# A change to a kernel

A Trainium2 kernel in raw Bass. Each change is traced through the code before it is run; then its result is given, and at the end why.

## The inputs

From the reference program:

~~~python
D_MODEL = 1024
BATCH = 1
SEQ = 512
DEPTH = 1
DEC_BATCH = 8
DEC_SEQ = 4
PAST_LEN = 2048
PAGE_SIZE = 128
HEAD_DIM = 64
NSA_HEADS = 8
NSA_KV_HEADS = 2
NSA_REP = NSA_HEADS // NSA_KV_HEADS
CMP_STRIDE = 16
CMP_BLOCK = 2 * CMP_STRIDE
CMP_HIDDEN = 2 * HEAD_DIM
SEL_BLOCK = 64
SEL_TOPN = 16
NSA_WINDOW = 512
NSA_QBLOCK = 64
DIL_HEADS = 4
DIL_CONFIGS = ((128, 1), (512, 4), (2048, 16))
N_DIL = 3
DIL_QBLOCK = 128
ROPE_THETA = 500000.0
ROPE_DIM = HEAD_DIM // 4
N_GROUPS = 4
EXPERTS_PER_GROUP = 8
N_EXPERTS = N_GROUPS * EXPERTS_PER_GROUP
EXPERT_TOPK = 2
EXPERT_FF = 256
MOE_BLOCK = 128
RMS_EPS = 1e-6
NSA_Q_DIM = NSA_HEADS * HEAD_DIM
NSA_KV_DIM = NSA_KV_HEADS * HEAD_DIM
DIL_DIM = DIL_HEADS * HEAD_DIM
SPLIT_POINTS = (NSA_Q_DIM,
                NSA_Q_DIM + 6 * NSA_KV_DIM,
                NSA_Q_DIM + 6 * NSA_KV_DIM + 3 * NSA_HEADS,
                NSA_Q_DIM + 6 * NSA_KV_DIM + 3 * NSA_HEADS + 3 * N_DIL * DIL_DIM)
~~~

The reference program's inputs, by name, type and shape:

~~~text
x_prompt: float32 [1, 512, 1024]
x_sample: float32 [8, 4, 1024]
cache_nsa_paged: float32 [1, 160, 128, 4, 2, 64]
cache_nsa_win: float32 [1, 8, 512, 2, 2, 64]
cache_dil_w128: float32 [1, 8, 128, 2, 4, 64]
cache_dil_w512: float32 [1, 8, 512, 2, 4, 64]
cache_dil_w2048: float32 [1, 8, 2048, 2, 4, 64]
page_table: int32 [8, 16]
norm_mix: float32 [1, 1024]
w_in: float32 [1, 1024, 5656]
cmp_pe_k: float32 [1, 32, 64]
cmp_w1_k: float32 [1, 2048, 128]
cmp_w2_k: float32 [1, 128, 64]
cmp_pe_v: float32 [1, 32, 64]
cmp_w1_v: float32 [1, 2048, 128]
cmp_w2_v: float32 [1, 128, 64]
w_branch_nsa: float32 [1, 512, 1024]
w_branch_dil: float32 [1, 256, 1024]
w_out: float32 [1, 1024, 1024]
norm_ffn: float32 [1, 1024]
router_grp_w: float32 [1, 1024, 4]
router_grp_b: float32 [1, 4]
router_exp_w: float32 [1, 1024, 32]
router_exp_b: float32 [1, 32]
expert_w_up: float32 [1, 32, 1024, 512]
expert_w_down: float32 [1, 32, 256, 1024]
norm_final: float32 [1024]
~~~

## The kernel

This version passes the check below. Parts that the changes do not touch are left out, as marked.

~~~python
import concourse.bass as bass
from concourse import mybir
from contextlib import ExitStack
import numpy as np
F32, I32, BF16 = mybir.dt.float32, mybir.dt.int32, mybir.dt.bfloat16
ALU, ACT, AX = mybir.AluOpType, mybir.ActivationFunctionType, mybir.AxisListType
P = 128
D = 1024
KD = D // P
TP, BS, SS = 512, 8, 4
TS = BS * SS
T = TP + TS
NT = TP // P
ROWS = [P] * NT + [TS]
HD, NH, KVH, REP = 64, 8, 2, 4
DH = 4
# ... lines 17 to 20 left out
QD, KVD, GD, DD = NH * HD, KVH * HD, 3 * NH, DH * HD
C_KV = QD
C_GATE = QD + 6 * KVD
C_DIL = C_GATE + GD
C_MRG = C_DIL + 9 * DD
C_KC, C_VC, C_KS, C_VS, C_KW, C_VW = (C_KV + i * KVD for i in range(6))
# ... lines 27 to 45 left out
SCALE = HD ** -0.5
# ... lines 47 to 61 left out
def col_q(g):
    return C_DIL + g * 3 * DD
# ... lines 64 to 67 left out
class Link:
    def __init__(self, eng, sem, base=None):
        self.eng, self.sem, self.base, self.n = eng, sem, base, 0
    def __call__(self, ins):
        self.n += 1
        ins.then_inc(self.sem, 1)
        if self.base is None:
            self.eng.wait_ge(self.sem, self.n)
        else:
            self.eng.wait_ge(self.sem, self.base + self.n + CREDIT)
# ... lines 78 to 88 left out
def bc(ap, axis, shape):
    return ap.unsqueeze(axis).to_broadcast(shape)
class Program:
# ... lines 92 to 95 left out
    def sb(self, ctx, name, shape, dt=F32):
        return ctx.enter_context(self.nc.sbuf_tensor(name, shape, dt))
# ... lines 98 to 101 left out
    def ps(self, ctx, name, shape):
        return ctx.enter_context(self.nc.psum_tensor(name, shape, F32))
    def sem(self, name):
        self.used.append(self.nc.alloc_semaphore(name=name))
        return self.used[-1]
# ... lines 107 to 111 left out
            def _(sp):
                sp.nop()
# ... lines 114 to 119 left out
            def _(sp):
                for s in self.uncredited:
                    sp.sem_inc(s, CREDIT)
# ... lines 123 to 271 left out
                def _(pool):
                    beside["on_pool"](pool)
                    pool.wait_ge(s_mm[1], NT + 1 + CREDIT)
                    self.bias_steps[0](pool)
# ... lines 276 to 529 left out
                def _(pool):
                    for t in range(NT + 1):
                        m = ROWS[t]
                        rotate(pool, 0, 2 * t, t, rows[:m, t, C_KS:C_KS + 4 * KVD].rearrange(
                            "p (a x h d) -> p a x h d", a=2, x=2, d=HD)[:, :, 0])
                        pool.wait_ge(s_qc, t + 1 + CREDIT)
                        pool.nop(nofuse=True)
                        rotate(pool, 0, 2 * t + 1, t, qrot[:m, t, :].rearrange("p (a h d) -> p a h d", a=1, d=HD))
    def move_cache(self, sp, src, dst, b):
        src, dst = self.i[src][0], self.o[dst][0]
        w, row = src.shape[1], int(np.prod(src.shape[2:]))
# ... lines 541 to 564 left out
            def _(sp):
                load_x(sp, 0)
                sp.dma_start(gain, self.i["norm_mix"][0].partition_broadcast(P)).then_inc(s_gain, 16)
                load_first_half(sp, 0, s_wh)
                load_x(sp, 1)
                load_first_half(sp, 1, s_w[0])
            @block.scalar
            def _(act):
                act.dma_start(self.ident[:, :], self.c["ident"]).then_inc(s_id, 16)
                act.wait_ge(s_eps, 1)
                act.activation(self.ones[:, :], self.eps[:, :], ACT.Sqrt)
            @block.vector
            def _(dve):
                dve.memset(self.eps[:, :], EPS).then_inc(s_eps, 1)
                dve.memset(self.w2k[:, :, :], 0.0).then_inc(s_eps, 1)
# ... lines 580 to 635 left out
    def k(self, name, parts=P):
        a, n = K_AT[name]
        return self.ks[:parts, a:a + n]
# ... lines 639 to 644 left out
    def prompt_nsa(self, rows, qrot, kcT, vc, spare, oT):
        nc = self.nc
        NC = NCH_P - 1
        PAIRS = NH // 2
        U = 2 * NT
        N = PAIRS * U
        EX = 3
# ... lines 652 to 808 left out
                def _(sp):
                    sp.dma_start(self.ks[:, :], self.c["sample"]).then_inc(s_ks, 16)
                    sp.wait_ge(s_z, 1)
                    for i in range(NT):
                        sp.dma_start(vcz[32 * i:32 * i + NC, i, :], vc[:, :]).then_inc(s_vz, 16)
                    for c in range(PAIRS):
                        sp.wait_ge(s_s, U * c + 1)
                        for j in range(BS // PAIRS):
                            self.move_cache(sp, "cache_dil_w2048", "dil2048_sample", BS // PAIRS * c + j)
                    sp.wait_ge(s_ks, 16)
                    sp.wait_ge(self.s_rows_out, 16 * self.n_rows_out)
                @block.gpsimd
                def _(pool):
                    pool.memset(vcz[:, :, :], 0.0).then_inc(s_z, 1)
                    pool.memset(cx[:, :, :], 0.0).then_inc(s_z, 1)
                    for k in range(N):
                        n = step(k)[3]
                        pool.wait_ge(s_co, k + 1)
                        part = ex[:, k % EX, :, 0:n]
                        pool.tensor_tensor(part, part, bc(st[:, k % 8, 3, :], 2, [P, 2, n]), ALU.mult).then_inc(s_sc, 1)
# ... lines 829 to 952 left out
    def prompt_dilated(self, rows, qrot, spare, oT):
        nc = self.nc
        PAIRS = DH // 2
# ... lines 956 to 961 stand in the diff
            i, g = divmod(r, 3)
            kb = list(range(max(i - 1, 0), i + 1)) if g == 0 else list(range(i + 1))
            return c, i, g, kb, len(kb) * P
        with ExitStack() as s:
            kT = spare.rearrange("p (c g t) -> p c g t", c=PAIRS, g=3)
            ex = self.sb(s, "pd_exp", [P, EX, 2, TP])
# ... lines 968 to 973 stand in the diff
            S = [self.ps(s, f"pd_S{b}", [P, 2, 512]) for b in range(2)]
            PT = self.ps(s, "pd_PT", [P, 2, 512])
# ... lines 976 to 981 stand in the diff
            s_nm = self.sem("pd_negmax_ready")
            s_ex = self.sem("pd_exp_done")
# ... lines 984 to 990 left out
# ... lines 991 to 996 stand in the diff
                    for part in range(2):
                        self.load_cache(sp, "g1", 0, part)
                    for c in range(PAIRS):
                        sp.wait_ge(s_s, U * c + 1)
                        for j in range(BS // PAIRS):
                            for src, dst in (("cache_dil_w128", "dil128_sample"), ("cache_nsa_win", "nsa_win_sample")):
# ... lines 1003 to 1008 stand in the diff
                        part = ex[:, k % EX, :, 0:n]
                        pool.tensor_tensor(part, part, bc(st[:, k // 3 % 4, 4, g, :], 2, [P, 2, n]), ALU.mult).then_inc(s_sc, 1)
                @block.tensor
                def _(pe):
# ... lines 1013 to 1048 left out
                    def values(k):
# ... lines 1050 to 1055 left out
                        for a, b in enumerate(kb):
                            for hh in range(2):
                                v = col_q(g) + 2 * DD + c * P + hh * HD
                                ins = pe.matmul(O[u % 2][hh * HD:(hh + 1) * HD, :], rows[:, b, v:v + HD],
# ... lines 1060 to 1069 stand in the diff
                            turn_probs(k + 1)
# ... lines 1071 to 1075 left out
                def _(act):
                    def exps(k):
                        c, i, g, kb, n = step(k)
                        act.wait_ge(s_nm, k + 1)
                        if k >= EX:
                            act.wait_ge(s_t[1], k - EX + 1)
                        for hh in range(2):
                            ins = act.activation(ex[:, k % EX, hh, 0:n], S[k % 2][:, hh, 0:n], ACT.Exp,
                                                 bias=st[:, k // 3 % 4, 1, g, hh:hh + 1], scale=SCALE,
                                                 accum_out=st[:, k // 3 % 4, 2, g, hh:hh + 1])
                        ins.then_inc(s_ex, 1)
                    def group_factors(u):
                        act.wait_ge(s_df, u + 1)
                        d = st[:, u % 4, 3].rearrange("p g h -> p (g h)")
                        act.activation(d, d, ACT.Exp, scale=SCALE).then_inc(s_ed, 1)
                    def copy_pT(k):
                        n = step(k)[4]
                        act.wait_ge(s_t[1], k + 1)
# ... lines 1094 to 1099 stand in the diff
                    for k in range(-6, N):
                        if 0 <= k + 4 < N:
                            exps(k + 4)
                            if (k + 4) % 3 == 2:
                                group_factors((k + 4) // 3)
                        if k >= 0:
                            copy_pT(k)
# ... lines 1107 to 1112 stand in the diff
                    def maxima(k):
# ... lines 1114 to 1117 left out
                        dve.tensor_scalar(st[:, at, 1, g, :], st[:, at, 0, g, :], -SCALE, None, ALU.mult).then_inc(s_nm, 1)
                    def max_differences(u):
                        link(dve.tensor_reduce(zs[:, 0, :], st[:, u % 4, 0].rearrange("p g h -> p h g"), AX.X, ALU.max))
                        dve.tensor_tensor(st[:, u % 4, 3], st[:, u % 4, 0], bc(zs[:, 0, :], 1, [P, 3, 2]), ALU.subtract).then_inc(s_df, 1)
                    def weights(u):
# ... lines 1123 to 1128 left out
                        dve.tensor_tensor(weight, factor, bc(zs[:, 1, :], 1, [P, 3, 2]), ALU.mult).then_inc(s_co, 1)
# ... lines 1130 to 1135 left out
                    def copy_o(u):
# ... lines 1137 to 1142 stand in the diff
                    dve.wait_ge(self.s_pages, 8 * 16)
                    for h in range(2):
                        dve.tensor_scalar(ix[:, 1 + h, :], ix[:, 0, :], float(2 * PAGE // STRIDE),
                                          self.k("chunk_in_page")[:, h:h + 1], ALU.mult, ALU.add).then_inc(s_ix, 1)
                    for k in range(-6, N):
                        if 0 <= k + 5 < N:
                            maxima(k + 5)
                        if 0 <= k + 4 < N and (k + 4) % 3 == 2:
                            max_differences((k + 4) // 3)
# ... lines 1152 to 1156 left out
                            copy_o(k // 3 - 1)
# ... lines 1158 to 1164 stand in the diff
        self.s_sd = [{"g1": self.nc.alloc_semaphore(name=f"sd_{part}_g1_loaded")} for part in "kv"]
    def dilated_buffers(self):
        shapes = {"g0": [P, 4, 2 * DD], "g2": [P, 4, SS, 2 * DD], "w": [P, 4, 4, 2 * KVD]}
# ... lines 1168 to 1171 left out
        for kind, shape in shapes.items():
            for which, part in enumerate("kv"):
                self.s_sd[which][kind] = self.sem(f"sd_{part}_{kind}_loaded")
# ... lines 1175 to 1177 left out
        self.qTz = self.nc.alloc_sbuf_tensor_at("sd_qTz", [P, 2, 4, SS, P], F32, offset=self.qTz_at)
    def load_cache(self, sp, kind, i, part):
# ... lines 1180 to 1183 left out
        else:
            cols = slice(part * DD, (part + 1) * DD)
            cache = self.i[f"cache_dil_w{WINDOWS[int(kind[1])]}"][0].rearrange("b t k h d -> b t (k h d)")
        for b in range(4):
            src = cache[4 * i + b:4 * i + b + 1, :, cols]
            if kind == "g0":
                sp.dma_start(kv[:, b, cols], src.rearrange("o c x -> c (o x)")).then_inc(done, 16)
# ... lines 1191 to 1278 stand in the diff
            assert self.nc.sbuf_base == self.dilated_at
            self.sb(s, "sd_kv_place", [P, 4 * 2 * DD * (1 + SS) + 4 * 4 * 2 * KVD])
            kv0, kv1, kv2, kvw = self.sd_kv["g0"], self.sd_kv["g1"], self.sd_kv["g2"], self.sd_kv["w"]
            qTz = self.qTz
            kT = self.sb(s, "sd_kT", [P, 2, 4, 512])
            e = self.sb(s, "sd_scores", [P, 480])
            ew = self.sb(s, "sd_scores_win", [P, 544])
            pT0 = self.sb(s, "sd_pT0", [P, P])
            pTz = self.sb(s, "sd_pTz", [P, 2, SS, P])
            pTn = self.sb(s, "sd_pTn", [TS, 4, P])
# ... lines 1289 to 1310 stand in the diff
            s_om = self.sem("sd_o_masked")
# ... lines 1312 to 1315 left out
            def k_block(b, m, a):
                kind, ch, _ = GROUPS[m]
# ... lines 1318 to 1322 left out
            with self.nc.Block() as block:
                @block.sync
                def _(sp):
# ... lines 1326 to 1343 stand in the diff
                    self.gather_half(pool, 0)
                @block.tensor
                def _(pe):
                    def trans(n):
                        i, m = divmod(n, M)
                        kind, ch, w = GROUPS[m]
                        if ch == 0:
                            pe.wait_ge(self.s_sd[0][kind], 64 * i + 64)
                        for b in range(4):
                            if n > 0:
                                pe.wait_ge(s_ev[b % 2], 2 * n + b // 2 - 1)
                            for a in range(w):
                                ins = pe.transpose(tp[b][:, a * P:(a + 1) * P], k_block(b, m, a), self.ident[:, :])
                            ins.then_inc(s_tp, 1)
                    def new_scores(i):
                        if i > 0:
# ... lines 1360 to 1368 stand in the diff
                        for which in range(2):
# ... lines 1370 to 1381 left out
                        else:
                            g = int(kind[1])
                            pe.wait_ge(s_q, i + 1)
                            for j in range(SS):
                                for b, r0 in enumerate(quarter):
                                    ins = pe.matmul(Sd[r0, g * P:(g + 1) * P], qTz[:, i, 2 * (g - 1) + ch, j, r0],
# ... lines 1388 to 1400 stand in the diff
                        pe.transpose(tq[0:TS, 3 * P:4 * P], ew[:, 512:544], self.ident[:, :]).then_inc(s_tp2, 1)
# ... lines 1402 to 1427 left out
                    def turn_outputs(i):
                        pe.wait_ge(s_om, i + 1)
                        for ch in range(2):
# ... lines 1431 to 1444 stand in the diff
                        score(n)
# ... lines 1446 to 1451 stand in the diff
                def copies(eng, copy, which, n):
                    w = GROUPS[n % M][2] * P
                    if n >= 2:
                        eng.wait_ge(s_S, n - 1)
                    for b in (which, which + 2):
                        eng.wait_ge(s_tp, 4 * n + b + 1)
# ... lines 1458 to 1477 stand in the diff
                            copy_probs(0)
                    exps(1)
                    copy_probs(1)
                @block.vector
                def _(dve):
                    link = Link(dve, s_dc)
                    def rows_of_step(ap, j):
                        return ap.rearrange("p m (b y) -> p m b y", b=4)[:, :, :, j * DH:(j + 1) * DH]
                    def stage_queries(i):
# ... lines 1487 to 1508 stand in the diff
                        turned = Op[:, P:3 * P].rearrange("p (g r) -> p g r", g=2)
# ... lines 1510 to 1515 stand in the diff
                        dve.wait_ge(s_pv["w"], i + 1)
                        dve.tensor_scalar(self.o_win[:, i, :], Op[:, DD:DD + KVD], st[:, 7:8], None, ALU.mult)
                        link(dve.tensor_scalar(od[:, :], Op[:, 0:DD], st[:, 6:7], None, ALU.mult))
                        dve.tensor_tensor(od[:, :].rearrange("p (h d) -> p h d", h=DH), od[:, :].rearrange("p (h d) -> p h d", h=DH),
                                          bc(k("hm_d"), 2, [P, DH, HD]), ALU.mult).then_inc(s_om, 1)
                    def outputs_out(i):
# ... lines 1522 to 1531 stand in the diff
                            copy_probs(0)
                        if n == M + 2:
# ... lines 1534 to 1545 left out
    def sample_nsa(self, oT):
# ... lines 1547 to 1549 left out
        KEYS = PAST + TS
        HP = STRIDE // 2
        XR = 2
        PAIRS = BS // 2
        units, place = [], {}
        def add(kind, n, h, j=-1):
# ... lines 1556 to 1573 left out
        for kind, n, h, j in units[:last_tail]:
# ... lines 1575 to 1658 left out
                def _(sp):
                    last = BS - 1
                    g = 2 * last - 1
                    sp.wait_ge(s_tp, 2 * place["s", last - 1, 1] + 2)
                    sp.wait_ge(s_ar, x_units_to(place["v", last - 1, 1]) + 1)
                    sp.wait_ge(s_v, g + 1)
                    self.load_branch(sp, "nsa")
                    sp.wait_ge(s_mm, products_to(place["v", last, 1]))
                    self.load_branch(sp, "dil")
                    sp.wait_ge(s_mm, products_to(place["s", last, 1]))
                    self.load_gates(sp, 0)
# ... lines 1670 to 2016 left out
                        dve.tensor_tensor(S[r, PAST:KEYS], mc[r, 3 * P:3 * P + TS], k("new_mask")[r, (p // 2) * TS:(p // 2 + 1) * TS],
                                          ALU.add).then_inc(s_mr, 1)
# ... lines 2019 to 2184 left out
        rows = slice(half * KD // 2, (half + 1) * KD // 2)
# ... lines 2186 to 2191 left out
    def mix(self, oT, x2, gain, pr, wo, wu, wd, sq, lg, ms):
# ... lines 2193 to 2195 left out
        QT = D // 4
# ... lines 2197 to 2313 left out
                def _(pool):
                    pool.wait_ge(s_v, KD)
                    pool.memset(h2T[:, :, T:(NT + 1) * P], 0.0).then_inc(s_pad, 1)
                    pool.memset(self.ex_h[:, :, :], 0.0).then_inc(self.s_hz, 1)
                    pool.wait_ge(s_router, 80)
                    pool.tensor_copy(self.ones_earlier[:, :], self.rs[:, R_AT["ones"][0]:R_AT["ones"][0] + 2 * P]).then_inc(self.s_rb, 1)
# ... lines 2320 to 2428 left out
            def sb(name, shape, dt=F32):
                return self.sb(s, "rt_" + name, shape, dt)
# ... lines 2431 to 2446 left out
            both = sb("both", [P, NTT, NE], BF16)
# ... lines 2448 to 2928 left out
    masks = np.zeros((P, MASKS_WIDTH), np.float32)
# ... lines 2930 to 2947 left out
    g, step, rep = low // 16, low // 4 % 4, low % 4
# ... lines 2949 to 2957 left out
    tl = np.arange(2)[None, :, None]
# ... lines 2959 to 2995 left out
def decoder_layer(nc, ins, consts, outs):
    with ExitStack() as ctx:
# ... lines 2998 to 3005 left out
        p.ident = p.sb(ctx, "ident", [P, P])
# ... lines 3007 to 3025 left out
        p.qT_nsa = place_for(4 * P).rearrange("p (t j r) -> p t j r", t=2, j=2)
        p.newkT = place_for(8 * TS).rearrange("p (c t) -> p c t", c=8)
        p.vnew = place_for(2 * KVD + 3 * DD, TS)
        p.o_win = place_for(2 * KVD).rearrange("p (t c) -> p t c", t=2)
        p.gate_rows = p.sb(sample, "gate_rows", [P, 2, 3])
# ... lines 3031 to 3038 left out
        p.qT_dil = p.sb(dilated, "qT_dil", [P, 2, 6, P])
# ... lines 3040 to 3045 left out
        rows = p.sb(rows_life, "rows", [P, NT + 1, C_MRG])
        p.x_src = [ins["x_prompt"][0, t * P:(t + 1) * P, :] for t in range(NT)]
        p.x_src.append(ins["x_sample"].rearrange("b s d -> (b s) d"))
        QR = (NT + 1) * QD
# ... lines 3050 to 3052 left out
        qrot = place[:, 0:QR].rearrange("p (t c) -> p t c", c=QD)
# ... lines 3054 to 3056 left out
        with ExitStack() as source:
# ... lines 3058 to 3071 left out
            p.finish_rows(rows, qrot, pc_src, kcT[:, :], vc[:, :], hT, hT_rest, staged)
        p.prompt_nsa(rows, qrot, kcT, vc, spare, oT)
        p.early_cache()
# ... lines 3075 to 3081 stand in the diff
        p.sample_nsa(oT)
# ... lines 3083 to 3129 left out
    arrays, ins, consts, outs = {}, {}, {}, {}
# ... lines 3131 to 3133 left out
        ins[name] = nc.dram_tensor(f"in_{name}", a.shape, mybir.dt.from_np(a.dtype), kind="ExternalInput").ap()
# ... lines 3135 to 3143 left out
~~~

## The check

Each version is built for the chip and then run in the instruction-level simulator with its race detector on. The run must end, and the outputs must be finite and agree with the reference within bounds. A version can fail by a data race, a semaphore race, a deadlock, NaN or inf, wrong values, a read of memory that it has not written, or a refusal by the build. The simulator fills memory that was never written with NaN and refuses most reads of bytes that still belong to an earlier tile. The race detector takes semaphore waits and drains, with what follows from them, as order. Queue order serves between TensorE's matmuls and transposes, except in the row-tile case below; on another engine it does not order a compute instruction's write after an earlier compute instruction's read, whatever the distance. It also counts as data races, when nothing orders them, two engines on one PSUM bank and 32-partition quadrant, reads included; two matmuls from different row tiles of one tiling mode into one bank and quadrant; and two Pool instructions in which different Q7 cores both read or both write the same 16 partitions, the cores being counted from each operand's start partition. A wait on an engine's compute instruction covers its earlier compute instructions. Most reads of SBUF or PSUM bytes last written under another tensor's name are refused, padding included.

## Change 1, to the kernel above

~~~diff
--- before.py
+++ after.py
@@ -956,6 +956,7 @@
         U = 3 * NT
         N = PAIRS * U
         EX = 5
+        FIRST = N - 4
         ix = self.page_rows
         def step(k):
             c, r = divmod(k, U)
@@ -968,6 +969,7 @@
             pT = qrot[:, 0:NT, :].rearrange("p (u h) c -> p u h c", u=2)
             st = self.sb(s, "pd_stats", [P, 4, 5, 3, 2])
             zs = self.sb(s, "pd_sums", [P, 2, 2])
+            gate_row = self.sb(s, "sq_gates", [P, 2, GD])
             assert self.nc.sbuf_base <= self.g1_at
             def qT(c, g):
                 return rows[:, g, c * TP:(c + 1) * TP]
@@ -976,6 +978,10 @@
             OB = [self.ps(s, f"pd_O{b}", [P, 512]) for b in range(2)]
             O = [OB[b][:, 0:P] for b in range(2)]
             first = [(PT[:, 0, :], PT[:, 1, :]), (S[1][:, 0, :], S[1][:, 1, :]), (OB[0][:, :], OB[1][:, :])]
+            tn = S[0][:, 0, 0:8 * TS].rearrange("p (c t) -> p c t", c=8)
+            td = S[0][:, 1, 0:6 * TS].rearrange("p (c t) -> p c t", c=6)
+            nk = S[1][:, 0, 0:8 * TS].rearrange("p (c t) -> p c t", c=8)
+            gt = S[1][:, 1, 0:2 * GD].rearrange("p (t x) -> p t x", t=2)
             s_qk = self.sem("pd_qk_transposed")
             s_qc = [self.sem("pd_qT_copied"), self.sem("pd_kT_copied")]
             s_s = self.sem("pd_scores_ready")
@@ -991,6 +997,10 @@
             s_o = self.sem("pd_o_written")
             s_dc = self.sem("pd_dve_chain")
             s_ix = self.sem("page_rows_ready")
+            s_z = self.sem("sq_queries_zeroed")
+            s_tr, s_nk, s_gt = self.sem("sq_queries_turned"), self.sem("sq_new_k_turned"), self.sem("sq_gates_selected")
+            s_cp = [self.sem("sq_queries_by_act"), self.sem("sq_queries_by_dve")]
+            s_vn, s_gm = self.sem("sq_new_copied"), self.sem("sq_gates_masked")
             with nc.Block() as block:
                 @block.sync
                 def _(sp):
@@ -1003,6 +1013,14 @@
                                 self.move_cache(sp, src, dst, BS // PAIRS * c + j)
                 @block.gpsimd
                 def _(pool):
+                    pool.memset(self.qT_nsa[:, :, :, :], 0.0).then_inc(s_z, 1)
+                    pool.memset(self.qT_dil[:, :, :, :], 0.0).then_inc(s_z, 1)
+                    pool.tensor_copy(self.vnew[:, 0:KVD], rows[:TS, NT, C_VS:C_VS + KVD]).then_inc(s_vn, 1)
+                    pool.tensor_copy(self.vnew[:, KVD:2 * KVD], rows[:TS, NT, C_VW:C_VW + KVD]).then_inc(s_vn, 1)
+                    for g in range(3):
+                        c = col_q(g) + 2 * DD
+                        pool.tensor_copy(self.vnew[:, 2 * KVD + g * DD:2 * KVD + (g + 1) * DD],
+                                         rows[:TS, NT, c:c + DD]).then_inc(s_vn, 1)
                     for k in range(N):
                         c, i, g, kb, n = step(k)
                         pool.wait_ge(s_co, k // 3 + 1)
@@ -1060,10 +1078,33 @@
                                                 pT[:, k % 2, hh, a * P:(a + 1) * P], start=g == 0 and a == 0,
                                                 stop=g == 2 and a == len(kb) - 1)
                         ins.then_inc(s_pv, 1)
+                    def sample_queries():
+                        pe.wait_ge(s_ex, N)
+                        for j, src in enumerate((rows[:TS, NT, 0:QD], qrot[:TS, NT, :])):
+                            for c in range(4):
+                                pe.transpose(tn[:, 4 * j + c, :], src[:, c * P:(c + 1) * P], self.ident[:TS, :TS])
+                        for g in range(3):
+                            for ch in range(2):
+                                c = col_q(g) + ch * P
+                                ins = pe.transpose(td[:, 2 * g + ch, :], rows[:TS, NT, c:c + P], self.ident[:TS, :TS])
+                        ins.then_inc(s_tr, 1)
+                    def sample_keys_and_gates():
+                        cols = [C_KS, C_KW] + [col_q(g) + DD + ch * P for g in range(3) for ch in range(2)]
+                        for j, c in enumerate(cols):
+                            ins = pe.transpose(nk[:, j, :], rows[:TS, NT, c:c + P], self.ident[:TS, :TS])
+                        ins.then_inc(s_nk, 1)
+                        for tl in range(2):
+                            ins = pe.matmul(gt[:, tl, :], self.k("esel", TS)[:, tl * P:(tl + 1) * P], rows[:TS, NT, C_GATE:C_DIL],
+                                            start=True, stop=True)
+                        ins.then_inc(s_gt, 1)
                     for g in range(3):
                         for qk in range(2):
                             turn(0, g, qk, first[g][qk])
                     for k in range(-6, N):
+                        if k == FIRST:
+                            sample_queries()
+                        if k == FIRST + 1:
+                            sample_keys_and_gates()
                         if k + 6 < N:
                             scores(k + 6)
                         if 0 <= k + 1 < N:
@@ -1094,6 +1135,16 @@
                         if k >= 2:
                             act.wait_ge(s_pv, k - 1)
                         act.copy(pT[:, k % 2, 1, 0:n], PT[:, 1, 0:n]).then_inc(s_pc[1], 1)
+                    def sample_query(part):
+                        j, h = divmod(part, NH)
+                        g, rep = divmod(h, REP)
+                        if part == 0:
+                            act.wait_ge(s_z, 1)
+                            act.wait_ge(s_tr, 1)
+                        dst = self.qT_nsa[g * HD:(g + 1) * HD, :, j, :].rearrange("p t (s x) -> p t s x", s=4)
+                        act.copy(dst[:, :, :, g * 16 + rep:g * 16 + 16:4],
+                                 tn[h % 2 * HD:h % 2 * HD + HD, 4 * j + h // 2, :].rearrange("p (t s x) -> p t s x", t=2, s=4)
+                                 ).then_inc(s_cp[0], 1)
                     for g in range(3):
                         act.wait_ge(s_qk, 2 * g + 2)
                         act.copy(kT[:, 0, g, :], first[g][1]).then_inc(s_qc[1], 1)
@@ -1107,6 +1158,9 @@
                         if 1 <= k < 4:
                             act.wait_ge(s_qk, 6 + 2 * k)
                             act.copy(kT[:, 1, k - 1, :], PT[:, 1, :]).then_inc(s_qc[1], 1)
+                        if FIRST <= k:
+                            for part in range(2 * NH // (N - FIRST)):
+                                sample_query(2 * NH // (N - FIRST) * (k - FIRST) + part)
                 @block.vector
                 def _(dve):
                     link = Link(dve, s_dc)
@@ -1137,6 +1191,26 @@
                         c, i = divmod(u, NT)
                         dve.wait_ge(s_pv, 3 * u + 3)
                         dve.tensor_copy(oT[:, QD // P + c, i * P:(i + 1) * P], O[u % 2]).then_inc(s_o, 1)
+                    def sample_query(part):
+                        g, h = divmod(part, DH)
+                        if part == 0:
+                            dve.wait_ge(s_z, 2)
+                            dve.wait_ge(s_tr, 1)
+                        dst = self.qT_dil[h % 2 * HD:h % 2 * HD + HD, :, 2 * g + h // 2, :].rearrange("p t (s x) -> p t s x", s=4)
+                        dve.tensor_copy(dst[:, :, :, h:16:4],
+                                        td[h % 2 * HD:h % 2 * HD + HD, 2 * g + h // 2, :].rearrange("p (t s x) -> p t s x", t=2, s=4)
+                                        ).then_inc(s_cp[1], 1)
+                    def sample_keys():
+                        dve.wait_ge(s_nk, 1)
+                        dve.tensor_copy(self.newkT[:, :, :], nk[:, :, :]).then_inc(s_vn, 1)
+                    def sample_gates():
+                        dve.wait_ge(s_gt, 1)
+                        dve.tensor_tensor(gate_row[:, :, :].rearrange("p t (h x) -> p t h x", h=NH),
+                                          gt[:, :, :].rearrange("p t (h x) -> p t h x", h=NH),
+                                          bc(bc(self.k("hm"), 2, [P, NH, 3]), 1, [P, 2, NH, 3]), ALU.mult).then_inc(s_gm, 1)
+                        dve.wait_ge(s_gm, 1)
+                        dve.tensor_reduce(self.gate_rows[:, :, :], gate_row[:, :, :].rearrange("p t (h x) -> p t x h", h=NH),
+                                          AX.X, ALU.add).then_inc(s_vn, 1)
                     for g in range(3):
                         dve.wait_ge(s_qk, 2 * g + 1)
                         dve.tensor_copy(qT(0, g), first[g][0]).then_inc(s_qc[0], 1)
@@ -1158,7 +1232,12 @@
                         if 1 <= k < 4:
                             dve.wait_ge(s_qk, 6 + 2 * k - 1)
                             dve.tensor_copy(qT(1, k - 1), PT[:, 0, :]).then_inc(s_qc[0], 1)
+                        if FIRST <= k:
+                            for part in range(3 * DH // (N - FIRST)):
+                                sample_query(3 * DH // (N - FIRST) * (k - FIRST) + part)
+                    sample_keys()
                     copy_o(N // 3 - 1)
+                    sample_gates()
     def early_cache(self):
         self.g1_at = (self.nc.sbuf_top - 4 * 4 * SS * 2 * DD) // 32 * 32
         self.sd_kv = {"g1": self.nc.alloc_sbuf_tensor_at("sd_kv_g1", [P, 4, SS, 2 * DD], F32, offset=self.g1_at)}
@@ -1191,88 +1270,9 @@
             else:
                 src = src.rearrange("o (c j) x -> c (o j) x", j=16 if kind == "g2" else 4)
                 sp.dma_start(kv[:, b, :, cols], src[:, 0:SS, :]).then_inc(done, 16)
-    def sample_queries(self, rows, qrot):
-        nc = self.nc
-        k = self.k
-        t = NT
-        with ExitStack() as s:
-            row = qrot[:, 0, 0:2 * GD].rearrange("p (t x) -> p t x", t=2)
-            bank = {name: self.ps(s, f"sq_{name}", [P, 512]) for name in ("nsa_turned", "dil_turned", "new_k", "gates_by_row")}
-            tn = bank["nsa_turned"][:, 0:8 * TS].rearrange("p (c t) -> p c t", c=8)
-            td = bank["dil_turned"][:, 0:6 * TS].rearrange("p (c t) -> p c t", c=6)
-            nk = bank["new_k"][:, 0:8 * TS].rearrange("p (c t) -> p c t", c=8)
-            gt = bank["gates_by_row"][:, 0:2 * GD].rearrange("p (t x) -> p t x", t=2)
-            s_z = self.sem("sq_queries_zeroed")
-            s_tr, s_nk, s_gt = self.sem("sq_queries_turned"), self.sem("sq_new_k_turned"), self.sem("sq_gates_selected")
-            s_cp = [self.sem("sq_queries_by_act"), self.sem("sq_queries_by_dve")]
-            s_vn, s_v = self.sem("sq_new_copied"), self.sem("sq_dve_chain")
-            with nc.Block() as block:
-                @block.sync
-                def _(sp):
-                    self.load_cache(sp, "g2", 0, 0)
-                @block.tensor
-                def _(pe):
-                    for j, src in enumerate((rows[:TS, t, 0:QD], qrot[:TS, t, :])):
-                        for c in range(4):
-                            pe.transpose(tn[:, 4 * j + c, :], src[:, c * P:(c + 1) * P], self.ident[:TS, :TS])
-                    for g in range(3):
-                        for ch in range(2):
-                            c = col_q(g) + ch * P
-                            ins = pe.transpose(td[:, 2 * g + ch, :], rows[:TS, t, c:c + P], self.ident[:TS, :TS])
-                    ins.then_inc(s_tr, 1)
-                    cols = [C_KS, C_KW] + [col_q(g) + DD + ch * P for g in range(3) for ch in range(2)]
-                    for j, c in enumerate(cols):
-                        ins = pe.transpose(nk[:, j, :], rows[:TS, t, c:c + P], self.ident[:TS, :TS])
-                    ins.then_inc(s_nk, 1)
-                    for tl in range(2):
-                        ins = pe.matmul(gt[:, tl, :], k("esel", TS)[:, tl * P:(tl + 1) * P], rows[:TS, t, C_GATE:C_DIL],
-                                        start=True, stop=True)
-                    ins.then_inc(s_gt, 1)
-                @block.scalar
-                def _(act):
-                    act.wait_ge(s_z, 1)
-                    act.wait_ge(s_tr, 1)
-                    for j in range(2):
-                        for h in range(NH):
-                            g, rep = divmod(h, REP)
-                            dst = self.qT_nsa[g * HD:(g + 1) * HD, :, j, :].rearrange("p t (s x) -> p t s x", s=4)
-                            act.copy(dst[:, :, :, g * 16 + rep:g * 16 + 16:4],
-                                     tn[h % 2 * HD:h % 2 * HD + HD, 4 * j + h // 2, :].rearrange("p (t s x) -> p t s x", t=2, s=4)
-                                     ).then_inc(s_cp[0], 1)
-                @block.vector
-                def _(dve):
-                    link = Link(dve, s_v)
-                    dve.memset(self.qTz[:, 0], 0.0)
-                    dve.wait_ge(s_z, 2)
-                    dve.wait_ge(s_tr, 1)
-                    for g in range(3):
-                        for h in range(DH):
-                            dst = self.qT_dil[h % 2 * HD:h % 2 * HD + HD, :, 2 * g + h // 2, :].rearrange("p t (s x) -> p t s x", s=4)
-                            dve.tensor_copy(dst[:, :, :, h:16:4],
-                                            td[h % 2 * HD:h % 2 * HD + HD, 2 * g + h // 2, :].rearrange("p (t s x) -> p t s x", t=2, s=4)
-                                            ).then_inc(s_cp[1], 1)
-                    dve.wait_ge(s_nk, 1)
-                    dve.tensor_copy(self.newkT[:, :, :], nk[:, :, :]).then_inc(s_vn, 1)
-                    dve.wait_ge(s_gt, 1)
-                    link(dve.tensor_tensor(row[:, :, :].rearrange("p t (h x) -> p t h x", h=NH),
-                                           gt[:, :, :].rearrange("p t (h x) -> p t h x", h=NH),
-                                           bc(bc(k("hm"), 2, [P, NH, 3]), 1, [P, 2, NH, 3]), ALU.mult))
-                    dve.tensor_reduce(self.gate_rows[:, :, :], row[:, :, :].rearrange("p t (h x) -> p t x h", h=NH),
-                                      AX.X, ALU.add).then_inc(s_vn, 1)
-                @block.gpsimd
-                def _(pool):
-                    pool.memset(self.qT_nsa[:, :, :, :], 0.0).then_inc(s_z, 1)
-                    pool.memset(self.qT_dil[:, :, :, :], 0.0).then_inc(s_z, 1)
-                    pool.tensor_copy(self.vnew[:, 0:KVD], rows[:TS, t, C_VS:C_VS + KVD]).then_inc(s_vn, 1)
-                    pool.tensor_copy(self.vnew[:, KVD:2 * KVD], rows[:TS, t, C_VW:C_VW + KVD]).then_inc(s_vn, 1)
-                    for g in range(3):
-                        c = col_q(g) + 2 * DD
-                        pool.tensor_copy(self.vnew[:, 2 * KVD + g * DD:2 * KVD + (g + 1) * DD],
-                                         rows[:TS, t, c:c + DD]).then_inc(s_vn, 1)
-                    pool.memset(self.qTz[:, 1], 0.0)
     def sample_dilated(self, oT):
         k = self.k
-        GROUPS = [("g1", 0, 4), ("g1", 1, 4), ("g2", 0, 4), ("g2", 1, 4), ("w", 0, 4), ("g0", 0, 2)]
+        GROUPS = [("g1", 0, 4), ("g1", 1, 4), ("g0", 0, 2), ("w", 0, 4), ("g2", 0, 4), ("g2", 1, 4)]
         M = len(GROUPS)
         KINDS = ("g1", "g2", "g0", "w")
         with ExitStack() as s:
@@ -1289,22 +1289,23 @@
             pTw = self.sb(s, "sd_pTw", [P, 512])
             st = self.sb(s, "sd_stats", [P, 8])
             od = self.sb(s, "sd_o", [P, DD])
+            neww = self.sb(s, "sd_new_window", [P, 2, TS])
             assert self.nc.sbuf_base <= self.qTz_at
             Sd = self.ps(s, "sd_Sd", [P, 512])
             Sw = self.ps(s, "sd_Sw", [P, 512])
             tp = [self.ps(s, f"sd_tp{b}", [P, 512]) for b in range(4)]
             tq = self.ps(s, "sd_tq", [P, 512])
             Op = self.ps(s, "sd_O", [P, 512])
-            Sn = Sd[:, 480:512]
-            s_q = self.sem("sd_queries_staged")
+            s_q, s_qz = self.sem("sd_queries_staged"), self.sem("sd_queries_zeroed")
+            s_qc = self.sem("sd_first_queries_zeroed")
             s_zp = self.sem("sd_pTz_zeroed")
             s_tp = self.sem("sd_k_transposed")
             s_ev = [self.sem("sd_kT_by_dve"), self.sem("sd_kT_by_act")]
             s_S = self.sem("sd_scored")
-            s_new = self.sem("sd_new_scored")
+            s_new, s_wn = self.sem("sd_new_scored"), self.sem("sd_new_window_scored")
             s_sm = self.sem("sd_scores_masked")
-            s_nm = self.sem("sd_negmax_ready")
-            s_ex = self.sem("sd_exp_done")
+            s_nw, s_nm = self.sem("sd_negmax_win_ready"), self.sem("sd_negmax_ready")
+            s_xw, s_ex = self.sem("sd_exp_win_done"), self.sem("sd_exp_done")
             s_tp2 = self.sem("sd_probs_transposed")
             s_pt = [self.sem("sd_pT_by_dve"), self.sem("sd_pT_by_act")]
             s_pv = {kind: self.sem(f"sd_pv_{kind}_done") for kind in KINDS}
@@ -1326,18 +1327,19 @@
                     def next_keys(m, kind):
                         sp.wait_ge(s_tp, 4 * m + 4)
                         self.load_cache(sp, kind, 1, 0)
-                    for kind in ("w", "g0"):
+                    for kind in ("g0", "w", "g2"):
                         self.load_cache(sp, kind, 0, 0)
                     next_keys(1, "g1")
                     for kind in ("g2", "g0", "w"):
                         self.load_cache(sp, kind, 0, 1)
-                    for m, kind in ((3, "g2"), (4, "w"), (5, "g0")):
+                    for m, kind in ((2, "g0"), (3, "w"), (5, "g2")):
                         next_keys(m, kind)
                     for kind in KINDS:
                         sp.wait_ge(s_pv[kind], 1)
                         self.load_cache(sp, kind, 1, 1)
                 @block.gpsimd
                 def _(pool):
+                    pool.memset(self.qTz[:, 1], 0.0).then_inc(s_qz, 1)
                     pool.memset(pTz[:, :, :, :], 0.0).then_inc(s_zp, 1)
                     pool.wait_ge(s_tp, 8 * M)
                     pool.nop(nofuse=True)
@@ -1360,9 +1362,13 @@
                             pe.wait_ge(s_sm, i)
                         for g in range(3):
                             for ch in range(2):
-                                pe.matmul(Sd[:, 3 * P + g * TS:3 * P + (g + 1) * TS], self.qT_dil[:, i, 2 * g + ch, :],
+                                ins = pe.matmul(Sd[:, 3 * P + g * TS:3 * P + (g + 1) * TS], self.qT_dil[:, i, 2 * g + ch, :],
                                           self.newkT[:, 2 + 2 * g + ch, :], start=ch == 0, stop=ch == 1)
-                        pe.matmul(Sn, self.qT_nsa[:, i, 1, :], self.newkT[:, 1, :], start=True, stop=True).then_inc(s_new, 1)
+                        ins.then_inc(s_new, 1)
+                    def new_window_scores():
+                        for i in range(2):
+                            ins = pe.matmul(tq[:, i * TS:(i + 1) * TS], self.qT_nsa[:, i, 1, :], self.newkT[:, 1, :], start=True, stop=True)
+                        ins.then_inc(s_wn, 1)
                     def score(n):
                         i, m = divmod(n, M)
                         kind, ch, _ = GROUPS[m]
@@ -1388,13 +1394,15 @@
                                                     k_all[:, b, j * P:(j + 1) * P], start=ch == 0 and j == 0,
                                                     stop=ch == 1 and j == SS - 1)
                         ins.then_inc(s_S, 1)
+                    def turn_window_probs(i):
+                        pe.wait_ge(s_xw, i + 1)
+                        for a in range(4):
+                            ins = pe.transpose(Sw[:, a * P:(a + 1) * P], ew[:, a * P:(a + 1) * P], self.ident[:, :])
+                        ins.then_inc(s_tp2, 1)
                     def turn_probs(i):
                         pe.wait_ge(s_ex, i + 1)
                         for g in range(3):
                             ins = pe.transpose(Op[:, g * P:(g + 1) * P], e[:, g * P:(g + 1) * P], self.ident[:, :])
-                        ins.then_inc(s_tp2, 1)
-                        for a in range(4):
-                            ins = pe.transpose(Sw[:, a * P:(a + 1) * P], ew[:, a * P:(a + 1) * P], self.ident[:, :])
                         ins.then_inc(s_tp2, 1)
                         for g in range(3):
                             pe.transpose(tq[0:TS, g * P:(g + 1) * P], e[:, 3 * P + g * TS:3 * P + (g + 1) * TS], self.ident[:, :])
@@ -1431,14 +1439,16 @@
                             ins = pe.matmul(tq[:, ch * 16:ch * 16 + 16], od[:, ch * P:(ch + 1) * P], k("row_tok_d"),
                                             start=True, stop=True)
                         ins.then_inc(s_ot, 1)
+                    trans(0)
                     new_scores(0)
-                    trans(0)
+                    new_window_scores()
                     for n in range(2 * M):
                         if n + 1 < 2 * M and n != M + 1:
                             trans(n + 1)
                         if n == M:
                             new_scores(1)
                         if n == M + 1:
+                            turn_window_probs(0)
                             turn_probs(0)
                         if n == M + 4:
                             turn_outputs(0)
@@ -1446,6 +1456,8 @@
                         if n == M + 1:
                             values(0)
                             trans(n + 1)
+                        if n == 2 * M - 1:
+                            turn_window_probs(1)
                     turn_probs(1)
                     values(1)
                     turn_outputs(1)
@@ -1458,20 +1470,24 @@
                         copy(kT[:, n % 2, b, 0:w], tp[b][:, 0:w]).then_inc(s_ev[which], 1)
                 @block.scalar
                 def _(act):
+                    def window_exps(i):
+                        act.wait_ge(s_nw, i + 1)
+                        act.activation(ew[:, :], ew[:, :], ACT.Exp, bias=st[:, 3:4], scale=SCALE,
+                                       accum_out=st[:, 5:6]).then_inc(s_xw, 1)
                     def exps(i):
                         act.wait_ge(s_nm, i + 1)
-                        act.activation(e[:, :], e[:, :], ACT.Exp, bias=st[:, 2:3], scale=SCALE, accum_out=st[:, 4:5])
-                        act.activation(ew[:, :], ew[:, :], ACT.Exp, bias=st[:, 3:4], scale=SCALE,
-                                       accum_out=st[:, 5:6]).then_inc(s_ex, 1)
+                        act.activation(e[:, :], e[:, :], ACT.Exp, bias=st[:, 2:3], scale=SCALE, accum_out=st[:, 4:5]).then_inc(s_ex, 1)
                     def copy_probs(i):
                         if i > 0:
                             act.wait_ge(s_pv["w"], i)
-                        act.wait_ge(s_tp2, 3 * i + 2)
+                        act.wait_ge(s_tp2, 3 * i + 1)
                         act.copy(pTw[:, :], Sw[:, :]).then_inc(s_pt[1], 1)
                         act.wait_ge(s_tp2, 3 * i + 3)
                         act.copy(pTn[:, :, :], tq[0:TS, :].rearrange("p (a r) -> p a r", a=4)).then_inc(s_pt[1], 1)
                     for n in range(2 * M):
                         copies(act, act.copy, 1, n)
+                        if n % M == 4:
+                            window_exps(n // M)
                         if n == M:
                             exps(0)
                         if n == M + 1:
@@ -1487,22 +1503,27 @@
                         for j in range(SS):
                             ins = dve.tensor_copy(rows_of_step(qTz[:, i, :, j, :], j), rows_of_step(self.qT_dil[:, i, 2:6, :], j))
                         ins.then_inc(s_q, 1)
+                    def window_masks(i):
+                        dve.wait_ge(s_S, M * i + 4)
+                        if i > 0:
+                            dve.wait_ge(s_tp2, 3 * i)
+                        dve.tensor_copy(ew[:, 0:512], Sw[:, :])
+                        link(dve.tensor_copy(ew[:, 512:544], neww[:, i, :]))
+                        first = ew[:, 0:512].rearrange("p (j c) -> p j c", j=4)[:, :, 0]
+                        link(dve.tensor_tensor(first, first, k("win_mask"), ALU.add))
+                        link(dve.tensor_reduce(st[:, 1:2], ew[:, :], AX.X, ALU.max))
+                        dve.tensor_scalar(st[:, 3:4], st[:, 1:2], -SCALE, None, ALU.mult).then_inc(s_nw, 1)
                     def masks(i):
                         dve.wait_ge(s_new, i + 1)
                         dve.wait_ge(s_S, M * i + M)
                         if i > 0:
                             dve.wait_ge(s_tp2, 3 * i)
-                        dve.tensor_tensor(e[:, :], Sd[:, 0:480], k("dil_mask")[:, i * 480:(i + 1) * 480], ALU.add)
-                        dve.tensor_copy(ew[:, 0:512], Sw[:, :])
-                        link(dve.tensor_tensor(ew[:, 512:544], Sn, k("new_mask")[:, i * TS:(i + 1) * TS], ALU.add))
-                        first = ew[:, 0:512].rearrange("p (j c) -> p j c", j=4)[:, :, 0]
-                        link(dve.tensor_tensor(first, first, k("win_mask"), ALU.add))
-                        dve.tensor_reduce(st[:, 0:1], e[:, :], AX.X, ALU.max)
-                        dve.tensor_reduce(st[:, 1:2], ew[:, :], AX.X, ALU.max).then_inc(s_sm, 1)
+                        dve.tensor_tensor(e[:, :], Sd[:, 0:480], k("dil_mask")[:, i * 480:(i + 1) * 480], ALU.add).then_inc(s_sm, 1)
                         dve.wait_ge(s_sm, i + 1)
-                        dve.tensor_scalar(st[:, 2:4], st[:, 0:2], -SCALE, None, ALU.mult).then_inc(s_nm, 1)
+                        link(dve.tensor_reduce(st[:, 0:1], e[:, :], AX.X, ALU.max))
+                        dve.tensor_scalar(st[:, 2:3], st[:, 0:1], -SCALE, None, ALU.mult).then_inc(s_nm, 1)
                     def copy_probs(i):
-                        dve.wait_ge(s_tp2, 3 * i + 1)
+                        dve.wait_ge(s_tp2, 3 * i + 2)
                         dve.tensor_copy(pT0[:, :], Op[:, 0:P])
                         if i == 0:
                             dve.wait_ge(s_zp, 1)
@@ -1510,6 +1531,7 @@
                         for j in range(SS):
                             ins = dve.tensor_copy(rows_of_step(pTz[:, :, j, :], j), rows_of_step(turned, j))
                         ins.then_inc(s_pt[0], 1)
+                        dve.wait_ge(s_xw, i + 1)
                         dve.wait_ge(s_ex, i + 1)
                         link(dve.reciprocal(st[:, 6:8], st[:, 4:6]))
                     def outputs(i):
@@ -1522,10 +1544,19 @@
                         dve.wait_ge(s_ot, i + 1)
                         dve.tensor_copy(oT[:, QD // P:, TP + 16 * i:TP + 16 * i + 16],
                                         tq[:, 0:32].rearrange("p (a r) -> p a r", a=2)).then_inc(s_end, 1)
+                    dve.memset(qTz[:, 0], 0.0).then_inc(s_qc, 1)
+                    dve.wait_ge(s_qc, 1)
                     stage_queries(0)
-                    stage_queries(1)
                     for n in range(2 * M):
                         copies(dve, dve.tensor_copy, 0, n)
+                        if n == 0:
+                            dve.wait_ge(s_wn, 1)
+                            link(dve.tensor_tensor(neww[:, :, :].rearrange("p i t -> p (i t)"), tq[:, 0:2 * TS], k("new_mask"), ALU.add))
+                        if n == 1:
+                            dve.wait_ge(s_qz, 1)
+                            stage_queries(1)
+                        if n % M == 4:
+                            window_masks(n // M)
                         if n == M:
                             masks(0)
                         if n == M + 1:
@@ -3075,7 +3106,6 @@
         p.prompt_dilated(rows, qrot, spare, oT)
         p.clear_semaphores()
         p.dilated_buffers()
-        p.sample_queries(rows, qrot)
         rows_life.close()
         p.sample_dilated(oT)
         dilated.close()
~~~

### Trace

1. Inventory, in diff order.
- `prompt_dilated`: FIRST; `gate_row` (192 bytes); views tn, td (two banks of S[0]) and nk, gt (two banks of S[1]); eight semaphores; five kinds of added work on Pool, PE, ACT and DVE.
- `sample_queries` removed, with its g2 key load and both qTz memsets.
- GROUPS becomes g1, g1, g0, w, g2, g2.
- `sample_dilated`: neww (256 bytes); Sn dropped for tq[:, 0:64]; s_qz, s_qc, s_wn, s_nw, s_xw added; SP order changed; window softmax split off; qTz zeroing moved in; the call removed.

2. Is S free when PE overwrites it? N = 2·12 = 24, so FIRST = 20. `sample_queries` runs at k=20 after `pe.wait_ge(s_ex, N)`. The last scores are scores(23), at PE k=17. exps(23) runs at ACT k=19 after s_nm 24, which follows every DVE maximum read. s_ex 24 therefore covers all ACT and DVE reads of S[0] and S[1]. PE issues no scores from k=18 on. Both overwrites are ordered.

3. Can that wait deadlock? exps(23) needs s_t[1] ≥ 19, from turn_probs(18) at PE k=17. ACT k=19 also does group_factors(7), needing s_df 8 from DVE k=19, and copy_pT(19), whose turn is at PE k=18. None of these needs PE k=20. ACT and DVE block on s_tr only inside k=20, and PE reaches it before turn_probs(21). PE's values(19) and earlier need copies made at ACT and DVE k ≤ 19. No cycle in the printed lines.

4. Bank collisions. Each S tensor is [P,2,512] fp32, two banks. tn (256 columns) is read by ACT, td (192) by DVE; the increment of s_tr is on the last td transpose. PE then writes nk in S[1] bank 0 while td or tn is read, and gt in bank 1 while nk may be read. All differ, and `dve.wait_ge(s_gt, 1)` precedes the gt read. Every added transpose has its 32 input rows at partition 0, one row tile; older matmuls in those banks were complete by s_ex.

5. Source bytes. qT covers `rows[:, g, ...]` with g 0 to 2, pT covers `qrot[:, 0:NT]`; the sample data sits in block NT=4 of both. Neither overwrite touches it. esel and hm lie in ks, waited for in prompt_nsa.

6. Part counts. ACT: 16/4 = 4 per trip, parts 0..3 at k=20 through 12..15 at k=23. DVE: 12/4 = 3, ending with part 11. Both wait for s_z (1 and 2) and s_tr at part 0. The zeroing precedes the copies. gate_row is written, `dve.wait_ge(s_gm, 1)`, then reduced. The Pool copies start at partition 0, if vnew does as before.

7. Do qT_nsa, newkT or vnew share bytes with something live in prompt_dilated, now that they are written earlier? They come from place_for, whose backing is left out; qT_dil is its own allocation. No printed line in prompt_dilated accesses such backing. This stays open without evidence of a fault. Growth of 192 bytes under `assert self.nc.sbuf_base <= self.g1_at` cannot be summed.

8. The removed block's duties. g2 keys: now in `for kind in ("g0", "w", "g2")`, ahead of SP's first wait, so trans(4) gets its 64. qTz half 0: DVE memset, `dve.wait_ge(s_qc, 1)`, stage_queries(0). Half 1: Pool memset with s_qz; DVE waits at n=1, then stage_queries(1) gives s_q 2, which score(6) awaits. Both zeroings precede their PE readers.

9. SP with the new order. next_keys(1,"g1") waits s_tp 8, after both g1 transposes; (2,"g0") waits 12, (3,"w") 16, (5,"g2") 24. Each is the last transpose of its kind. Value loads are issued after s_tp 8, before values(0) needs them. trans(8) wants g0 at 128, issued after s_tp 12. No circular wait.

10. Accumulation bits in Sd. `first_mm` clears bank × quadrant bits. new_scores(0) finishes before score(0). g1 chunks are n=0,1; g0 is n=2; g2 chunks are n=4,5; w at n=3 goes to Sw. No start falls between two chunks of one group. new_scores(1) runs at n=6, after score(5), before score(6), and waits s_sm 1. masks(0) signals that on the very instruction that reads Sd.

11. New window scores. Two closed matmuls fill tq[:, 0:64], s_wn 1; DVE at n=0 adds the mask, 64 columns matching two TS slices. The next tq write is turn_probs(0), behind s_ex 1, behind s_nm from later DVE work. One PSUM and one SBUF input is legal.

12. window_masks(0) at n=4: s_S 4 covers score(3), which is w. The Sw copy and neww copy are covered by the link; mask and maximum are linked too; s_nw 1 releases ACT's exp, s_xw 1. PE at n=7 overwrites Sw after s_xw 1, hence after the DVE read. ACT's copy waits s_tp2 1 and reads Sw while PE writes Op; DVE waits 2 and reads Op while PE writes tq. The third value, 3, frees tq for ACT. The renumbered waits fit.

13. Does score(9), w of i=1, overwrite Sw before pTw is copied? It used to be n=10. values(0) at n=7 consumes pTw and precedes it on PE; its s_pt wait is in left-out lines, unchanged by the diff. The transposition at n=7 and the consumption keep their order against n=9.

14. Second round. window_masks(1) at n=10 waits s_S 10 and s_tp2 3; all PE reads of ew, including columns 512:544, are in those three. st[3] was read by exp(0), covered by DVE's `wait_ge(s_xw, i + 1)`. exp(1) rewrites st[5] after s_nw 2, later than reciprocal(0). PE at n=10 needs copies(10), done before window_masks(1), and s_om 1 from n=8. At n=11, turn_window_probs(1) waits s_xw 2, needing only score(9). s_tp2 goes 4, 5, 6; waits are 4, 5, 6. masks(1) waits ≥ 3, enough for e.

15. The split st columns: max 0 and negation 2 for e, 1 and 3 for ew; the reciprocal waits both s_xw and s_ex. Biases and sums pair as before, so the values are unchanged.

16. Weighing. No fault follows from the printed lines. The riskiest new access is PE writing tn over S[0], closed by `pe.wait_ge(s_ex, N)`; next, Sw reuse, closed by `pe.wait_ge(s_xw, i + 1)`. What remains is left-out placement of place_for and the space asserts. The forecast is a pass.

Verdict before the run: it passes the check (chance of passing: 79 in 100).

### Result

The version passed the check.

## Why change 1 passed

A near version failed with a data race:

~~~text
PsumBankConflict: PSUM bank conflict (core 0): DVE READ(pd_O1) and the earlier PE WRITE(pd_O1) both use PSUM bank 7, partitions 0-31, and nothing orders them: the earlier instruction is PE instruction #3001 and engine DVE is only synchronized with PE instructions through #2996.
Prior Instruction I-4278 :  PE Matmult out=[dt.float32@pd_O1_set:[[512, 64], [1, 128]]] in=[dt.float32@qrot_and_spare_set+128:[[5696, 128], [1, 128]], dt.float32@rows_set+6192:[[18040, 128], [1, 64]]] start_tensor_calc=False stop_tensor_calc=False tile_size=(128, 64) tile_position=(0, 0) 
[cut]
~~~

From that version to this one (the hunks that bear on the fault; 10 others are left out):

~~~diff
--- before.py
+++ after.py
@@ -957,4 +957,5 @@
         N = PAIRS * U
         EX = 5
+        FIRST = N - 4
         ix = self.page_rows
         def step(k):
@@ -978,9 +979,8 @@
             O = [OB[b][:, 0:P] for b in range(2)]
             first = [(PT[:, 0, :], PT[:, 1, :]), (S[1][:, 0, :], S[1][:, 1, :]), (OB[0][:, :], OB[1][:, :])]
-            tn = OB[0][:, P:3 * P].rearrange("p (c t) -> p c t", c=8)
-            nk = OB[1][:, P:3 * P].rearrange("p (c t) -> p c t", c=8)
-            td = [OB[1][:, 3 * P + c * TS:3 * P + (c + 1) * TS] for c in range(4)]
-            td += [OB[0][:, 3 * P + c * TS:3 * P + (c + 1) * TS] for c in range(2)]
-            gt = OB[0][:, 3 * P + 2 * TS:3 * P + 2 * TS + 2 * GD].rearrange("p (t x) -> p t x", t=2)
+            tn = S[0][:, 0, 0:8 * TS].rearrange("p (c t) -> p c t", c=8)
+            td = S[0][:, 1, 0:6 * TS].rearrange("p (c t) -> p c t", c=6)
+            nk = S[1][:, 0, 0:8 * TS].rearrange("p (c t) -> p c t", c=8)
+            gt = S[1][:, 1, 0:2 * GD].rearrange("p (t x) -> p t x", t=2)
             s_qk = self.sem("pd_qk_transposed")
             s_qc = [self.sem("pd_qT_copied"), self.sem("pd_kT_copied")]
@@ -1080,6 +1080,5 @@
                         ins.then_inc(s_pv, 1)
                     def sample_queries():
-                        for qk in range(2):
-                            pe.wait_ge(s_qc[qk], 3)
+                        pe.wait_ge(s_ex, N)
                         for j, src in enumerate((rows[:TS, NT, 0:QD], qrot[:TS, NT, :])):
                             for c in range(4):
@@ -1103,7 +1102,7 @@
                             turn(0, g, qk, first[g][qk])
                     for k in range(-6, N):
-                        if k == -2:
+                        if k == FIRST:
                             sample_queries()
-                        if k == -1:
+                        if k == FIRST + 1:
                             sample_keys_and_gates()
                         if k + 6 < N:
@@ -1151,6 +1150,4 @@
                         act.copy(kT[:, 0, g, :], first[g][1]).then_inc(s_qc[1], 1)
                     for k in range(-6, N):
-                        if 6 <= k < 6 + 2 * NH:
-                            sample_query(k - 6)
                         if 0 <= k + 4 < N:
                             exps(k + 4)
@@ -1162,4 +1159,7 @@
                             act.wait_ge(s_qk, 6 + 2 * k)
                             act.copy(kT[:, 1, k - 1, :], PT[:, 1, :]).then_inc(s_qc[1], 1)
+                        if FIRST <= k:
+                            for part in range(2 * NH // (N - FIRST)):
+                                sample_query(2 * NH // (N - FIRST) * (k - FIRST) + part)
                 @block.vector
                 def _(dve):
@@ -1220,10 +1220,4 @@
                                           self.k("chunk_in_page")[:, h:h + 1], ALU.mult, ALU.add).then_inc(s_ix, 1)
                     for k in range(-6, N):
-                        if 6 <= k < 6 + 3 * DH:
-                            sample_query(k - 6)
-                        elif k == 6 + 3 * DH:
-                            sample_keys()
-                        elif k == 7 + 3 * DH:
-                            sample_gates()
                         if 0 <= k + 5 < N:
                             maxima(k + 5)
@@ -1239,5 +1233,10 @@
                             dve.wait_ge(s_qk, 6 + 2 * k - 1)
                             dve.tensor_copy(qT(1, k - 1), PT[:, 0, :]).then_inc(s_qc[0], 1)
+                        if FIRST <= k:
+                            for part in range(3 * DH // (N - FIRST)):
+                                sample_query(3 * DH // (N - FIRST) * (k - FIRST) + part)
+                    sample_keys()
                     copy_o(N // 3 - 1)
+                    sample_gates()
     def early_cache(self):
         self.g1_at = (self.nc.sbuf_top - 4 * 4 * SS * 2 * DD) // 32 * 32
~~~

The easiest place to break was the PSUM home of the sample transposes while the attention loop was still running. `S = [self.ps(s, f"pd_S{b}", [P, 2, 512]) for b in range(2)]` gives four banks, and `tn`, `td`, `nk` and `gt` take one each. With N = 24 the last `scores(23)` is issued at k = 17. `pe.wait_ge(s_ex, N)` at k = FIRST = 20 then makes PE wait until every exp has read S, and with them the maxima before `s_nm`. After that PE writes S only with the new products, each signalled before its reader starts.

The near version put the same views in `OB[0]` and `OB[1]`, whose first 128 columns are `O`, and read them from k = 6 on. PE's `values` kept writing `O[u % 2]`. The message names `DVE READ(pd_O1)` against a PE Matmult into `pd_O1`, bank 7, with PE #3001 beyond the #2996 that DVE had synchronized with. The PE side matches a `values` product. The DVE side is likely a `td` or `nk` copy, since the message does not print it. Disjoint columns did not help. The check and the Trainium skill's PSUM page give the rule: two engines may not touch one bank and 32-partition quadrant at once. The skill says the chip raises an error too; not run there.

The trace in hindsight. The forecast was right. Steps 2 and 4 decided it: `s_ex` at 24 covers the readers of S, and each new product group has its own bank.

Step 7 is false in "No printed line in prompt_dilated accesses such backing": the added lines write `self.qT_nsa`, `self.vnew` and `self.newkT` there. Its doubts about shared bytes and the `g1_at` space assert are settled by the pass, in the simulator and build only.

Step 14 is false in "needing only score(9)": `s_xw` 2 also needs `s_tp2` 3, and `copies` at n = 10 on both engines, so `s_tp` up to 44 from trans(10). All of these precede n = 11 on PE, so no deadlock follows.

Steps 13 and 14 rested partly on left-out lines for the `s_pt` wait and for where outputs(0) runs.

To carry over. When work is moved into a running PSUM loop, check by bank and quadrant, not by columns, whether another engine still writes or reads that bank during the new reads, and which wait proves that its old use has ended.
